# A change to a kernel

A Trainium2 kernel in raw Bass. Each change is traced through the code before it is run; then its result is given, and at the end why.

## The inputs

From the reference program:

~~~python
D_MODEL = 1024
BATCH = 1
SEQ = 1024
DEPTH = 1
MEM_LEN = 256
RW_HEADS = 8
RW_HEAD_DIM = 64
RW_WIDTH = RW_HEADS * RW_HEAD_DIM
DECAY_LORA = 64
AAA_LORA = 64
GATE_LORA = 128
RW_COLS = 3 * RW_WIDTH + DECAY_LORA + AAA_LORA + GATE_LORA
GN_EPS = 64e-5
ML_HEADS = 4
ML_HEAD_DIM = 128
ML_WIDTH = ML_HEADS * ML_HEAD_DIM
ML_CONV = 4
ML_CHUNK = 64
ML_COLS = 4 * ML_WIDTH + 2 * ML_HEADS
ML_NORM_EPS = 1e-6
IN_COLS = RW_COLS + ML_COLS + 2 * D_MODEL
D_FF = 2816
FFN_HALF = 0.5
XA_HEADS = 4
XA_HEAD_DIM = D_MODEL // XA_HEADS
NORM_EPS = 1e-5
kernel_name = "hybrid_rwkv7_mlstm_macaron_memxattn"
~~~

The reference program's inputs, by name, type and shape:

~~~text
x: float32 [1, 1024, 1024]
mem: float32 [1, 256, 1024]
ffn1_norm: float32 [1, 1024]
ffn1_w_gate: float32 [1, 1024, 2816]
ffn1_w_up: float32 [1, 1024, 2816]
ffn1_w_down: float32 [1, 2816, 1024]
mix_norm: float32 [1, 1024]
w_in: float32 [1, 1024, 5896]
rw_mu: float32 [1, 1792]
rw_w0: float32 [1, 512]
rw_w2: float32 [1, 64, 512]
rw_a0: float32 [1, 512]
rw_a2: float32 [1, 64, 512]
rw_g2: float32 [1, 128, 512]
rw_k_k: float32 [1, 512]
rw_k_a: float32 [1, 512]
rw_r_k: float32 [1, 8, 64]
rw_gn_w: float32 [1, 512]
rw_gn_b: float32 [1, 512]
ml_conv_w: float32 [1, 4, 1024]
ml_conv_b: float32 [1, 1024]
ml_i_b: float32 [1, 4]
ml_f_b: float32 [1, 4]
ml_norm: float32 [1, 512]
w_up_rw: float32 [1, 512, 1024]
w_up_ml: float32 [1, 512, 1024]
w_out: float32 [1, 1024, 1024]
xa_norm: float32 [1, 1024]
mem_norm: float32 [1, 1024]
xa_wq: float32 [1, 1024, 1024]
xa_wkv: float32 [1, 1024, 2048]
xa_wo: float32 [1, 1024, 1024]
ffn2_norm: float32 [1, 1024]
ffn2_w_gate: float32 [1, 1024, 2816]
ffn2_w_up: float32 [1, 1024, 2816]
ffn2_w_down: float32 [1, 2816, 1024]
final_norm: float32 [1024]
~~~

## The kernel

This version passes the check below. Parts that the changes do not touch are left out, as marked.

~~~python
from contextlib import ExitStack, nullcontext
import numpy as np
import concourse.bass as bass
from concourse import mybir
P = 128
D = 1024
T = 1024
KD = D // P
HALF = 512
NHALF = T // HALF
MEM = 256
FF = 2816
FFC = FF // P
FF_PARTS = (8, 8, 6)
SEG = 128
NSEG = T // SEG
NH = 8
HD = 64
RC = 4
MH = 4
XH = 4
RW_UNITS = 14
ML_UNITS = 16
# ... lines 24 to 37 left out
C_ID, C_ONES, C_HONES, C_LOW, C_UP, C_UPEQ, C_LEV = (n * P for n in range(7))
C_ADD = C_LEV + LEVELS * P
# ... lines 40 to 48 stand in the diff
        ("ml_norm", 4)]
VCOL = {}
NVEC = 0
for _n, _w in VECS:
    VCOL[_n] = NVEC
    NVEC += _w
class Steps:
    def __init__(self, sem, names):
        self.sem, self.names, self.n = sem, names, len(names)
        self.where = {name: k + 1 for k, name in enumerate(names)}
        self.next = 0
        assert len(self.where) == self.n
    def sig(self, name):
        assert self.names[self.next % self.n] == name, (name, self.names[self.next % self.n])
        self.next += 1
        return self.sem, 1
    def at(self, name, it):
        return self.sem, (it + 1) * self.n + self.where[name]
L_PE, L_ACT, L_POOL = ["lora"], ["th", "ad", "tw", "ta", "gt"], ["kkr", "sq"]
# ... lines 68 to 84 left out
XP_PE, XP_ACT, XP_DVE = ["S"], ["q", "e"], ["mx", "nmx", "r", "p"]
XO_PE, XO_ACT, XO_DVE = ["T", "O"], ["pt", "hi"], ["lo"]
ROWS_SEQ, ROWS_ACT, FINAL_SEQ = 11, 2, 52
def layer_kernel(nc, a, out):
    ctx = ExitStack()
    sems = {}
    def sem(name):
        if name not in sems:
            sems[name] = ctx.enter_context(nc.semaphore(name))
        return sems[name]
    def dram(name, shape):
        return nc.dram_tensor(name, shape, F32, kind="Internal").ap()
    x_park = dram("x_park", [P, KD, T])
    zrw_d = dram("zrw_d", [RW_UNITS, P, T])
    zml_d = dram("zml_d", [ML_UNITS, P, T])
    gates_d = dram("gates_d", [2, KD, P, T])
    y_d = dram("y_d", [KD, P, T])
    base = (nc.sbuf_base + 63) // 64 * 64
    end = nc.sbuf_usable_end
    top = {}
    def place(group, after, name, shape, dt=F32):
        at = top.get(group, top[after] if after else base)
        size = int(np.prod(shape[1:])) * 4
        top[group] = at + (size + 63) // 64 * 64
        assert top[group] <= end, (group, name, top[group] - end)
        return nc.alloc_sbuf_tensor_at(name, shape, dt, offset=at)
    cst = place("small", None, "cst", [P, NCONST])
# ... lines 112 to 117 stand in the diff
    hhi = place("common", "small", "hhi", [P, KD, T], F32R)
    hlo = place("common", "small", "hlo", [P, KD, T], F32R)
# ... lines 120 to 137 stand in the diff
    ifs = place("proj", "common", "ifs", [P, T])
    zs = place("mix", "small", "zs", [P, RW_UNITS, SEG])
# ... lines 140 to 145 left out
    def mix(name, shape=(P, RC, SEG), dt=F32):
# ... lines 147 to 165 left out
        nc.alloc_sbuf_tensor_at(n, [MH, T], F32, offset=end // 64 * 64 - (7 - k) * 4096)
        for k, n in enumerate(("ifr", "brow", "nrow", "mrow", "arow", "erow", "grow")))
    assert top["mix"] <= end // 64 * 64 - 4 * 4096 and top["proj"] <= end // 64 * 64 - 7 * 4096
    yhi = place("merge", "common", "yhi", [P, KD, T], F32R)
    ylo = place("merge", "common", "ylo", [P, KD, T], F32R)
# ... lines 171 to 191 stand in the diff
    def con(col, n=P, rows=P):
        return cst[0:rows, col:col + n]
    def v1(name, k=0):
# ... lines 195 to 205 stand in the diff
    unit_used = sem("unit_used")
    act_free = sem("act_free")
    dve_free = sem("dve_free")
    phase_end = sem("phase_end")
    dve_seq = sem("dve_seq")
# ... lines 211 to 216 left out
    z_out = [sem("z_out0"), sem("z_out1")]
    silu_made = sem("silu_made")
    store = sem("store")
# ... lines 220 to 228 stand in the diff
    sg_in = [sem("sg_in0"), sem("sg_in1")]
    mg_act = Steps(sem("mg_act"), ["h0", "h1"])
    mg_dve = Steps(sem("mg_dve"), ["p0", "q0", "mo0", "l0", "p1", "q1", "mo1", "l1"])
    l_pe, l_act, l_pool = (Steps(sem(n), x) for n, x in (("l_pe", L_PE), ("l_act", L_ACT), ("l_pool", L_POOL)))
    f_pe, f_act, f_dve, f_pool = (Steps(sem(n), x) for n, x in (
        ("f_pe", F_PE), ("f_act", F_ACT), ("f_dve", F_DVE), ("f_pool", F_POOL)))
    b_pe, b_act, b_dve, b_pool = (Steps(sem(n), x) for n, x in (
        ("b_pe", B_PE), ("b_act", B_ACT), ("b_dve", B_DVE), ("b_pool", B_POOL)))
    m_pe, m_act, m_dve, m_pool = (Steps(sem(n), x) for n, x in (
        ("m_pe", M_PE), ("m_act", M_ACT), ("m_dve", M_DVE), ("m_pool", M_POOL)))
    xp_pe, xp_act, xp_dve = (Steps(sem(n), x) for n, x in (("xp_pe", XP_PE), ("xp_act", XP_ACT), ("xp_dve", XP_DVE)))
# ... lines 240 to 256 stand in the diff
            stream.append(([f"wd{f}_{part}"], KD, c_, 0))
# ... lines 258 to 260 left out
        for names, n, tiles, first in stream:
# ... lines 262 to 268 left out
        def advance(self, unit=0, act=0, dve=0, a=0, z=0, norm=0, norms=0):
            self.unit += unit
            self.act += act
            self.dve += dve
            self.a += a
            self.z += z
            self.norm += norm
            self.norms += norms
    def barrier(eng, c):
        c.phase += 1
        eng.drain().then_inc(phase_end, 1)
        eng.wait_ge(phase_end, 3 * c.phase)
    def loop(eng, n):
        return eng.Fori(0, n) if n > 1 else nullcontext(0)
# ... lines 283 to 294 left out
    def bank_act(n):
        return G[n % 2]
    def bank_dve(n):
        return G[2 + n % 2]
# ... lines 299 to 315 left out
        for names, n, tiles, first, u0 in runs():
# ... lines 317 to 329 left out
    def _(pool):
# ... lines 331 to 334 left out
        tt = nc.gpsimd.tensor_tensor
# ... lines 336 to 342 left out
        def iteration(i, front, back, more=True):
            F, B, M = f_pool, b_pool, m_pool
# ... lines 345 to 392 left out
            pool.wait_ge(*m_dve.at("y1", i))
            tt(hm[:], hm[:], vbc("ml_norm", SEG), ALU.mult).then_inc(*M.sig("y2"))
# ... lines 395 to 407 stand in the diff
                                        ALU.subtract).then_inc(split_made, 1)
            if names == ["up"]:
                pool.wait_ge(phase_end, 3 * MIX_READY)
# ... lines 411 to 417 left out
    def _(pe):
# ... lines 419 to 427 left out
        def product(bank, k, tiles, hi, lo, chunk_ready=None):
# ... lines 429 to 446 left out
        def pairs(n, first, body):
# ... lines 448 to 450 left out
                    body(i, False)
# ... lines 452 to 458 stand in the diff
                    (act_bank if by == "act" else dve_bank)(i * 2 + (count + r))
                    unit_ready(i * 2 + (c.unit + r))
# ... lines 461 to 473 stand in the diff
                last = nc.tensor.matmul(bank_dve(c.dve)[:, h, 0:cols], con(C_ONES), acc[:, h * cols:(h + 1) * cols],
                                        start=True, stop=True)
# ... lines 476 to 487 stand in the diff
                        act_bank(i * 2 + (c.act + r))
# ... lines 489 to 494 stand in the diff
                                hlo).then_inc(unit_used, 1)
                pairs(n, part == 0, body)
                c.advance(unit=2 * n, act=n, dve=n, a=n)
                def activation_chunk(t):
                    pe.wait_ge(a_lo, c.a + 2 - n + t)
                gemm(KD, "dve", tiles=n, hi=ahi, lo=alo, chunk_ready=activation_chunk)
# ... lines 501 to 509 left out
        def iteration(i, front, back, more=True):
            F, B, M = f_pe, b_pe, m_pe
# ... lines 512 to 737 left out
        def attend(i, front, back):
# ... lines 739 to 755 left out
            if back:
                pe.wait_ge(*xo_act.at("pt", j))
                pe.wait_ge(*xo_dve.at("lo", j - 1))
                for n in range(KD):
                    for m in range(2):
# ... lines 761 to 771 stand in the diff
        barrier(pe, c)
        barrier(pe, c)
# ... lines 774 to 795 stand in the diff
        act.sem_inc(act_free, credit)
        for s in (*z_out, silu_made, yr_out, ym_out):
            act.sem_inc(s, 16)
        for s in ACT_STEPS:
            act.sem_inc(s.sem, s.n)
        activation = nc.scalar.activation
        def log_exp_tables():
# ... lines 803 to 818 stand in the diff
            activation(r, ms, ACT.Ln).then_inc(act_seq, 1)
            c.seq += 1
# ... lines 821 to 853 stand in the diff
            act.wait_ge(z_out[r], (turn + 1) * 16)
# ... lines 855 to 889 stand in the diff
            act.dma_start(grow[:], ifs[MH:2 * MH, :]).then_inc(x_in, 16)
# ... lines 891 to 900 stand in the diff
                act.wait_ge(z_out[r], (c.z + 1) * 16)
        def store_output(j):
            act.wait_ge(*b_pool.at("y4", j))
            act.dma_start(y_d[0:RC].rearrange("r p t -> p r t")[:, :, bass.ds(j * SEG, SEG)], yo[:]).then_inc(yr_out, 16)
# ... lines 905 to 921 left out
        def iteration(i, front, back, more=True):
            F, B, M = f_act, b_act, m_act
# ... lines 924 to 1038 left out
        def keys_values():
# ... lines 1040 to 1044 left out
            with act.Fori(0, KD // 2) as i:
                for r in range(2):
# ... lines 1047 to 1054 stand in the diff
            if front:
                act.wait_ge(*xp_pe.at("S", i - 1))
                activation(qs[:], qT[:, :, bass.ds(i * SEG, SEG)], ACT.Copy).then_inc(*xp_act.sig("q"))
# ... lines 1058 to 1060 left out
            if front:
                act.wait_ge(*xp_dve.at("nmx", i))
                for h in range(XH):
                    last = activation(sx[:, h, :], flat(g0[:])[:, h * MEM:(h + 1) * MEM], ACT.Exp, scale=XA_SCALE,
                                      bias=mx[:, XH + h:XH + h + 1], accum_out=mx[:, 2 * XH + h:2 * XH + h + 1])
# ... lines 1066 to 1089 stand in the diff
        act.dma_start(loraw[:, 0, :], a["lora_wa"]).then_inc(x_in, 16)
        act.dma_start(loraw[:, 1, :], a["lora_g"]).then_inc(x_in, 16)
        act.wait_ge(x_in, 4 * 16)
# ... lines 1093 to 1095 left out
        act.wait_ge(ym_out, (NSEG + 1) * 16)
# ... lines 1097 to 1128 stand in the diff
        dve.sem_inc(dve_free, credit)
        dve.sem_inc(a_lo, 1)
        for s in DVE_STEPS:
            dve.sem_inc(s.sem, s.n)
        tt, ts, stt = nc.vector.tensor_tensor, nc.vector.tensor_scalar, nc.vector.scalar_tensor_tensor
        def step(ins):
            c.seq += 1
            ins.then_inc(dve_seq, 1)
# ... lines 1137 to 1153 stand in the diff
            ts(ms, src_ps, 1.0 / D, EPS, ALU.mult, ALU.add).then_inc(norm_ms, 1)
            dve.wait_ge(norm_r, c.norms + 1)
            step(stt(t, r, -0.5, r, ALU.mult, ALU.mult))
# ... lines 1157 to 1218 stand in the diff
                    for j in range(1, 4):
# ... lines 1220 to 1226 stand in the diff
            tt(flat(w[:]), flat(w[:]), flat(v[:]), ALU.mult).then_inc(*S.sig(names[1]))
            dve.wait_ge(*S.at(names[1], i))
            stt(flat(r[:]), flat(w[:]), 1.5, flat(r[:]), ALU.add, ALU.mult).then_inc(*S.sig(names[2]))
            dve.wait_ge(*S.at(names[2], i))
        def iteration(i, front, back):
            F, B, M = f_dve, b_dve, m_dve
            j = i - 1
            g0, g1, g2, m0, m1 = G[0], G[1], G[2], G[3][:, 0, :], G[3][:, 1, :]
# ... lines 1235 to 1394 left out
        def attend(i, front, back):
# ... lines 1396 to 1408 left out
                   ALU.mult).then_inc(*S.sig("p"))
# ... lines 1410 to 1433 stand in the diff
        for m in (Am, Bm, Mv, Mu, St, dec, CN):
            step(nc.vector.memset(m[:], 0.0))
        barrier(dve, c)
        pipelined(dve, iteration)
# ... lines 1438 to 1464 stand in the diff
    p, f = np.arange(P)[:, None], np.arange(P)[None, :]
# ... lines 1466 to 1494 left out
        at = 0
# ... lines 1496 to 1517 left out
    vecs = {n: g[n] if n == "final_norm" else g[n][0] for n, _ in VECS if n in g}
# ... lines 1519 to 1530 left out
~~~

## The check

Each version is built for the chip and then run in the instruction-level simulator with its race detector on. The run must end, and the outputs must be finite and agree with the reference within bounds. A version can fail by a data race, a semaphore race, a deadlock, NaN or inf, wrong values, a read of memory that it has not written, or a refusal by the build. The simulator fills memory that was never written with NaN and refuses most reads of bytes that still belong to an earlier tile.

## Change 1, to the kernel above

~~~diff
--- before.py
+++ after.py
@@ -40,9 +40,8 @@
 C_RST = C_ADD + P
 C_SEL = C_RST + RC * DEC
 C_RSC = C_SEL + MH * P
-C_ZERO = C_RSC + 1
-NCONST = C_ZERO + 1
-CONSTS = 3
+NCONST = C_RSC + 1
+CONSTS = 2
 VECS = [("ffn1_norm", 8), ("mix_norm", 8), ("xa_norm", 8), ("mem_norm", 8), ("ffn2_norm", 8), ("final_norm", 8),
         ("rw_mu", 14), ("rw_w0", 4), ("rw_a0", 4), ("rw_k_k", 4), ("rw_k_a", 4), ("rw_r_k", 4), ("rw_gn_w", 4),
         ("rw_gn_b", 4), ("conv_w0", 8), ("conv_w1", 8), ("conv_w2", 8), ("conv_w3", 8), ("conv_b", 8),
@@ -112,6 +111,8 @@
     vec = place("small", None, "vec", [P, NVEC])
     hw0 = place("small", None, "hw0", [P, 2 * RC])
     gbias = place("small", None, "gbias", [MH, 2])
+    zero = nc.alloc_sbuf_tensor_at("zero", [P, 1], F32, offset=top["small"] - 32)
+    mx = nc.alloc_sbuf_tensor_at("mx", [P, 4 * XH], F32, offset=top["small"] - 128)
     raw = place("common", "small", "raw", [P, 2, KD * P])
     whi = place("common", "small", "whi", [P, 2, KD * P], F32R)
     wlo = place("common", "small", "wlo", [P, 2, KD * P], F32R)
@@ -120,18 +121,23 @@
     xT = place("x", "common", "xT", [P, KD, T])
     ahi = place("ffn", "x", "ahi", [P, max(FF_PARTS), T], F32R)
     alo = place("ffn", "x", "alo", [P, max(FF_PARTS), T], F32R)
-    s0 = nc.alloc_sbuf_tensor_at("s0", [P, T], F32, offset=end // 64 * 64 - 8192)
-    s1 = nc.alloc_sbuf_tensor_at("s1", [P, T], F32, offset=end // 64 * 64 - 4096)
-    assert top["ffn"] <= end // 64 * 64 - 8192, top["ffn"] - end
-    def at_x(name, kib, shape):
-        at = top["x"] + kib * 1024
-        assert at + int(np.prod(shape[1:])) * 4 <= end
-        return nc.alloc_sbuf_tensor_at(name, shape, F32, offset=at)
-    nh = at_x("nh", 0, [P, 2, T])
-    nr = at_x("nr", 8, [P, T])
-    nsq = at_x("nsq", 24, [P, 2, T])
-    nt = at_x("nt", 56, [P, T])
-    nms = at_x("nms", 60, [P, T])
+    edge = end // 64 * 64
+    s0 = nc.alloc_sbuf_tensor_at("s0", [P, T], F32, offset=edge - 8192)
+    s1 = nc.alloc_sbuf_tensor_at("s1", [P, T], F32, offset=edge - 4096)
+    nrx = nc.alloc_sbuf_tensor_at("nrx", [P, T], F32, offset=edge - 12288)
+    assert top["ffn"] <= edge - 12288, top["ffn"] - edge
+    nsq = nc.alloc_sbuf_tensor_at("nsq", [P, 2, T], F32, offset=edge - 8192)
+    def inside(first, byte, name, shape, dt=F32):
+        at = top[first] + byte
+        assert at + int(np.prod(shape[1:])) * 4 <= edge
+        return nc.alloc_sbuf_tensor_at(name, shape, dt, offset=at)
+    ROW = 4 * T
+    nt_a, nms_a = inside("x", 6 * ROW, "nt_a", [P, T]), inside("x", 7 * ROW, "nms_a", [P, T])
+    nrm = inside("x", 8 * ROW, "nrm", [P, T])
+    dead = base + 4 * C_LOW
+    nt_b = nc.alloc_sbuf_tensor_at("nt_b", [P, T], F32, offset=dead)
+    nms_b = nc.alloc_sbuf_tensor_at("nms_b", [P, T], F32, offset=dead + ROW)
+    assert dead + 2 * ROW <= base + 4 * NCONST
     stg = place("proj", "common", "stg", [P, 2, T + 3])
     pd = place("proj", "common", "pd", [P, 2, T])
     po = place("proj", "common", "po", [P, 2, T])
@@ -171,21 +177,24 @@
     ysg = place("merge", "common", "ysg", [P, 2, T])
     sg = place("merge", "common", "sg", [P, 2, 2, T])
     mo = place("merge", "common", "mo", [P, 2, T])
-    qT = place("xa", "x", "qT", [P, KD, T])
-    kTx = place("xa", "x", "kTx", [P, KD, MEM])
-    vx = place("xa", "x", "vx", [P, 2, D])
-    qs = place("xa", "x", "qs", [P, KD, SEG])
-    sx = place("xa", "x", "sx", [P, XH, MEM])
-    px = place("xa", "x", "px", [P, XH, MEM])
-    pxt = place("xa", "x", "pxt", [P, XH, 2, SEG])
-    mx = place("xa", "x", "mx", [P, 4 * XH])
-    ox = place("xa", "x", "ox", [P, KD, SEG])
-    memx = at_x("memx", 12, [P, KD, MEM])
-    memq = at_x("memq", 20, [P, 2, MEM])
-    memh = at_x("memh", 22, [P, 2, MEM])
-    memhi = nc.alloc_sbuf_tensor_at("memhi", [P, KD, MEM], F32R, offset=top["x"] + 48 * 1024)
-    memlo = nc.alloc_sbuf_tensor_at("memlo", [P, KD, MEM], F32R, offset=top["x"] + 64 * 1024)
-    memr = at_x("memr", 72, [P, 3, MEM])
+    h_at = top["common"] - 2 * KD * ROW
+    def in_h(byte, name, shape, dt=F32):
+        assert byte + int(np.prod(shape[1:])) * 4 <= 2 * KD * ROW
+        return nc.alloc_sbuf_tensor_at(name, shape, dt, offset=h_at + byte)
+    KB = 1024
+    qT = in_h(0, "qT", [P, KD, T])
+    kTx = in_h(32 * KB, "kTx", [P, KD, MEM])
+    vx = in_h(40 * KB, "vx", [P, 2, D])
+    memhi = in_h(48 * KB, "memhi", [P, KD, MEM], F32R)
+    memlo = in_h(56 * KB, "memlo", [P, KD, MEM], F32R)
+    qs = in_h(48 * KB, "qs", [P, KD, SEG])
+    sx = in_h(52 * KB, "sx", [P, XH, MEM])
+    px = in_h(56 * KB, "px", [P, XH, MEM])
+    pxt = in_h(60 * KB, "pxt", [P, XH, 2, SEG])
+    memx = nc.alloc_sbuf_tensor_at("memx", [P, KD, MEM], F32, offset=edge - 8192)
+    memq = nc.alloc_sbuf_tensor_at("memq", [P, 2, MEM], F32, offset=dead)
+    memh = nc.alloc_sbuf_tensor_at("memh", [P, 2, MEM], F32, offset=dead + 2 * KB)
+    memr = nc.alloc_sbuf_tensor_at("memr", [P, 3, MEM], F32, offset=dead + 4 * KB)
     G = [nc.alloc_psum_tensor(f"G{n}", [P, NHALF, HALF], F32) for n in range(4)]
     def flat(ap):
         return ap.rearrange("p a b -> p (a b)")
@@ -195,11 +204,18 @@
         return vec[:, VCOL[name] + k:VCOL[name] + k + 1]
     def vbc(name, width):
         return vec[:, VCOL[name]:VCOL[name] + RC].unsqueeze(2).to_broadcast([P, RC, width])
-    const_loads = [(cst[:], a["consts"]), (vec[:], a["vecs"]), (gbias[:], a["gate_b"])]
+    const_loads = [(cst[:], a["consts"]), (gbias[:], a["gate_b"])]
     credit = 64
     consts_in = sem("consts_in")
     x_in = sem("x_in")
-    xc_in = [sem(f"xc_in{n}") for n in range(KD // 2)]
+    xc_in = [sem(f"xc_in{n}") for n in range(KD)]
+    vec_in = sem("vec_in")
+    nr_made = sem("nr_made")
+    f_silu = sem("f_silu")
+    f_scaled = sem("f_scaled")
+    xr_in = sem("xr_in")
+    zero_made = sem("zero_made")
+    pool_ready = sem("pool_ready")
     raw_in = [sem("raw_in0"), sem("raw_in1")]
     hi_made = sem("hi_made")
     split_made = sem("split_made")
@@ -220,9 +236,12 @@
     nsq_act = Steps(sem("nsq_act"), ["sq0", "sq1"])
     nsq_dve = Steps(sem("nsq_dve"), ["add0", "add1"])
     nh_act = Steps(sem("nh_act"), ["c0", "c1"])
-    nh_dve = Steps(sem("nh_dve"), ["h0", "h1", "l0", "l1"])
-    rp_dve = Steps(sem("rp_dve"), ["d0", "m0", "d1", "m1"])
-    cv_dve = Steps(sem("cv_dve"), [f"t{j}{r}" for r in range(2) for j in range(4)])
+    nh_dve = Steps(sem("nh_dve"), ["l0", "l1"])
+    mh_act = Steps(sem("mh_act"), ["c0", "c1"])
+    mh_dve = Steps(sem("mh_dve"), ["h0", "h1", "l0", "l1"])
+    rp_dve = Steps(sem("rp_dve"), [f"{x}{r}" for r in range(2) for x in "sdm"])
+    cv_dve = Steps(sem("cv_dve"), [f"{x}{r}" for r in range(2) for x in ("s", "t0", "t1", "t2", "t3")])
+    gt_dve = sem("gt_dve")
     sp_in = [sem("sp_in0"), sem("sp_in1")]
     sp_act = Steps(sem("sp_act"), ["c0", "c1"])
     sp_dve = Steps(sem("sp_dve"), ["l0", "l1"])
@@ -240,17 +259,17 @@
     xo_pe, xo_act, xo_dve = (Steps(sem(n), x) for n, x in (("xo_pe", XO_PE), ("xo_act", XO_ACT), ("xo_dve", XO_DVE)))
     zs_in, zm_in = sem("zs_in"), sem("zm_in")
     yr_out, ym_out = sem("yr_out"), sem("ym_out")
-    ACT_STEPS = (nsq_act, nh_act, sp_act, mg_act, l_act, f_act, b_act, m_act, xp_act, xo_act)
-    DVE_STEPS = (nsq_dve, nh_dve, rp_dve, cv_dve, sp_dve, mg_dve, f_dve, b_dve, m_dve, xp_dve, xo_dve)
+    ACT_STEPS = (nsq_act, nh_act, mh_act, sp_act, mg_act, l_act, f_act, b_act, m_act, xp_act, xo_act)
+    DVE_STEPS = (nsq_dve, nh_dve, mh_dve, rp_dve, cv_dve, sp_dve, mg_dve, f_dve, b_dve, m_dve, xp_dve, xo_dve)
     PE_STEPS = (l_pe, f_pe, b_pe, m_pe, xp_pe, xo_pe)
     POOL_STEPS = (l_pool, f_pool, b_pool, m_pool)
-    MIX_FREE, MIX_READY, MIX_DONE = 2, 3, 4
+    MIX_FREE, MIX_READY, MIX_DONE = 1, 2, 3
     stream = []
     for f in (1, 2):
         if f == 2:
             stream += [(["rw_in"], RW_UNITS, 8, 0), (["ml_in"], ML_UNITS, 8, 0), (["if_in"], 1, 8, 0),
-                       (["ga_in", "gb_in"], KD, 8, 0), (["up"], KD, 8, 0), (["w_out"], KD, 8, 0), (["wkv"], 2 * KD, 8, 0),
-                       (["wq"], KD, 8, 0), (["wo"], KD, 8, 0)]
+                       (["ga_in", "gb_in"], KD, 8, 0), (["up"], KD, 8, 0), (["w_out"], KD, 8, 0), (["wq"], KD, 8, 0),
+                       (["wkv"], 2 * KD, 8, 0), (["wo"], KD, 8, 0)]
         first = 0
         for part, c_ in enumerate(FF_PARTS):
             stream.append(([f"wg{f}", f"wu{f}"], c_, 8, first))
@@ -395,13 +414,14 @@
             pool.wait_ge(*M.at("y2", i))
             pool.wait_ge(ym_out, i * 16 + 16)
             tt(myo[:], hm[:], zm[:, 12:16, :], ALU.mult).then_inc(*M.sig("y3"))
-        pool.wait_ge(consts_in, CONSTS * 16)
+        nc.gpsimd.memset(zero[:], 0.0).then_inc(zero_made, 1)
+        pool.wait_ge(zero_made, 1)
         for names, n, tiles, first, u0 in runs():
             w, total = tiles * P, n * len(names)
             def split(k, u, turn):
                 pool.wait_ge(unit_used, u + (credit - 1))
                 pool.wait_ge(raw_in[k], turn * 16)
-                nc.gpsimd.tensor_tensor(whi[:, k, 0:w], raw[:, k, 0:w], cst[:, C_ZERO:C_ZERO + 1].to_broadcast([P, w]),
+                nc.gpsimd.tensor_tensor(whi[:, k, 0:w], raw[:, k, 0:w], zero[:].to_broadcast([P, w]),
                                         ALU.add).then_inc(hi_made, 1)
                 pool.wait_ge(hi_made, u + (credit + 1))
                 nc.gpsimd.tensor_tensor(wlo[:, k, 0:w], raw[:, k, 0:w], whi[:, k, 0:w].bitcast(F32),
@@ -452,7 +472,7 @@
             else:
                 with loop(pe, n // 2 if n > 1 else 1) as i:
                     body(i, False)
-        def gemm(n, by, tiles=8, hi=hhi, lo=hlo, chunk_ready=None):
+        def gemm(n, by, tiles=8, hi=hhi, lo=hlo, chunk_ready=None, after_first=None):
             count = c.act if by == "act" else c.dve
             def body(i, first):
                 for r in range(min(n, 2)):
@@ -461,13 +481,15 @@
                     bank = (bank_act if by == "act" else bank_dve)(count + r)
                     product(bank, (c.unit + r) % 2, range(tiles), hi, lo,
                             chunk_ready if first and r == 0 else None).then_inc(unit_used, 1)
+                    if first and r == 0 and after_first:
+                        after_first()
             pairs(n, chunk_ready, body)
             c.advance(unit=n, act=n if by == "act" else 0, dve=n if by == "dve" else 0)
-        def norm(acc, width, squares=4):
-            c.sq += squares
-            c.norm += 4
+        def norm(acc, width):
+            c.sq += 4
             c.norms += 1
             pe.wait_ge(*nsq_dve.at("add1", c.sq - 1))
+            pe.wait_ge(consts_in, CONSTS * 16)
             dve_bank(c.dve)
             cols = min(width, HALF)
             for h in range(width // cols):
@@ -476,12 +498,8 @@
             last.then_inc(norm_sum, 1)
             c.dve += 1
         def norm_chunk(t):
-            pe.wait_ge(*nh_dve.at(f"l{t % 2}", c.norm - 4 + t // 2))
-        def arrive():
-            c.phase += 1
-            pe.drain().then_inc(phase_end, 1)
-        def ffn():
-            norm(nt, T)
+            pe.wait_ge(*nh_dve.at(f"l{t % 2}", c.norm + t // 2))
+        def ffn(nt):
             for part, n in enumerate(FF_PARTS):
                 def body(i, first):
                     for r in range(2):
@@ -489,6 +507,9 @@
                         unit_ready(i * 4 + (c.unit + 2 * r))
                         product(bank_act(c.act + r), (c.unit + 2 * r) % 2, range(KD), hhi, hlo,
                                 norm_chunk if first and r == 0 else None).then_inc(unit_used, 1)
+                        if first and r == 0:
+                            norm(nt, T)
+                            c.norm += 4
                         dve_bank(i * 2 + (c.dve + r))
                         unit_ready(i * 4 + (c.unit + 2 * r + 1))
                         product(bank_dve(c.dve + r), (c.unit + 2 * r + 1) % 2, range(KD), hhi,
@@ -761,11 +782,9 @@
                         last = nc.tensor.matmul(flat(g2[:])[:, n * P:(n + 1) * P], vx[:, m, n * P:(n + 1) * P],
                                                 pxt[:, n // 2, m, :], start=m == 0, stop=m == 1)
                 last.then_inc(*xo_pe.sig("O"))
-        pe.wait_ge(consts_in, CONSTS * 16)
-        ffn()
-        norm(nt, T)
-        arrive()
-        gemm(RW_UNITS, "act", chunk_ready=norm_chunk)
+        ffn(nt_a[:])
+        gemm(RW_UNITS, "act", chunk_ready=norm_chunk, after_first=lambda: norm(nt_a[:], T))
+        c.norm += 4
         gemm(ML_UNITS, "act")
         gemm(1, "act")
         gemm(2 * KD, "act")
@@ -774,22 +793,21 @@
         pipelined(pe, iteration, ahead)
         barrier(pe, c)
         merge()
-        pe.wait_ge(*mg_dve.at("l1", 3))
-        barrier(pe, c)
-        gemm(2, "dve")
+        def merged_chunk(t):
+            pe.wait_ge(*mg_dve.at(f"l{t % 2}", t // 2))
+        gemm(KD, "dve", chunk_ready=merged_chunk)
+        gemm(4, "act", hi=ahi, lo=alo, chunk_ready=norm_chunk, after_first=lambda: norm(nt_b[:], T))
+        c.norm += 4
         norm(memr[:, 2, :], MEM)
-        gemm(KD - 2, "dve")
-        pe.wait_ge(*nh_dve.at("l1", c.norm - 1))
-        norm(nt, T)
+        gemm(KD - 4, "act", hi=ahi, lo=alo)
+        pe.wait_ge(*mh_dve.at("l1", 3))
         keys_values()
-        arrive()
-        gemm(KD, "act", chunk_ready=norm_chunk)
         barrier(pe, c)
         pipelined(pe, attend)
         barrier(pe, c)
-        gemm(KD, "dve")
-        ffn()
-        norm(nt, T)
+        gemm(KD, "dve", hi=ahi, lo=alo)
+        ffn(nt_b[:])
+        norm(nt_b[:], T)
     @block.scalar
     def _(act):
         c = Count()
@@ -803,16 +821,23 @@
             nc.scalar.preload_act_table_set("natural_log_exp_and_others")
         def output_ready(u):
             act.wait_ge(unit_used, u + (credit + 1))
-        def squares(src, sq, residual=False, first=0, chunks=KD):
-            with loop(act, chunks // 2) as i:
-                for n in range(2):
-                    if residual:
-                        act.wait_ge(dve_free, i * 2 + (c.dve + n + 1 + credit))
-                    act.wait_ge(*nsq_dve.at(f"add{n}", i + (c.sq - 1)))
-                    activation(sq[:, n, :], src[:, i * 2 + (first + n), :], ACT.Square).then_inc(*nsq_act.sig(f"sq{n}"))
-            c.sq += chunks // 2
-            if residual:
-                c.advance(unit=chunks, dve=chunks)
+        def split_chunks(gain, hi, ready, park=False):
+            for k in range(KD):
+                ready(k)
+                x_ = xT[:, k, :]
+                if park:
+                    act.dma_start(x_park[:, k, :], x_).then_inc(store, 16)
+                if gain:
+                    activation(hi[:, k, :], x_, ACT.Copy, scale=v1(gain, k)).then_inc(*nh_act.sig(f"c{k % 2}"))
+                act.wait_ge(*nsq_dve.at(f"add{k % 2}", c.sq + k // 2 - 1))
+                activation(nsq[:, k % 2, :], x_, ACT.Square).then_inc(*nsq_act.sig(f"sq{k % 2}"))
+            c.sq += 4
+            c.norm += 4 if gain else 0
+        def residual(gain, hi, park=False):
+            def ready(k):
+                act.wait_ge(dve_free, c.dve + k + 1 + credit)
+            split_chunks(gain, hi, ready, park)
+            c.advance(unit=KD, dve=KD)
         def norm_root(ms, r):
             log_exp_tables()
             act.wait_ge(norm_ms, c.norms + 1)
@@ -821,33 +846,28 @@
             act.wait_ge(act_seq, c.seq)
             activation(r, r, ACT.Exp, scale=-0.5).then_inc(norm_r, 1)
             c.advance(norms=1, dve=1)
-        def norm_part(i, n, h, hi):
-            act.wait_ge(*nh_dve.at(f"h{n}", i + c.norm))
-            activation(hi[:, i * 2 + n, :], h[:, n, :], ACT.Copy).then_inc(*nh_act.sig(f"c{n}"))
-        def norm(ms, r, h, hi):
-            norm_root(ms, r)
-            if hi is not None:
-                with act.Fori(0, KD // 2) as i:
-                    for n in range(2):
-                        norm_part(i, n, h, hi)
-            c.advance(norm=4)
-        def norm_x(hi=hhi):
-            norm(nms[:], nr[:], nh, hi)
-        def ffn():
-            norm_x()
+        def mem_norm():
+            for k in range(KD):
+                act.wait_ge(*nsq_dve.at(f"add{k % 2}", c.sq + k // 2 - 1))
+                activation(memq[:, k % 2, :], memx[:, k, :], ACT.Square).then_inc(*nsq_act.sig(f"sq{k % 2}"))
+            c.sq += 4
+            norm_root(memr[:, 0, :], memr[:, 1, :])
+            for k in range(KD):
+                act.wait_ge(*mh_dve.at(f"h{k % 2}", k // 2))
+                activation(memhi[:, k, :], memh[:, k % 2, :], ACT.Copy).then_inc(*mh_act.sig(f"c{k % 2}"))
+        def ffn(gain, hi, nms, park=False):
+            norm_root(nms, nrx[:])
             for n in FF_PARTS:
                 with loop(act, n // 2) as i:
                     for r in range(2):
-                        output_ready(i * 4 + (c.unit + 2 * r))
-                        act.wait_ge(dve_free, i * 2 + (c.dve + r + credit))
-                        act.wait_ge(*nh_dve.at("l1", c.norm - 1))
-                        activation(s0[:], flat(bank_act(c.act + r)[:]), ACT.Silu).then_inc(act_free, 1)
+                        act.wait_ge(act_free, i * 2 + (c.act + r + 1 + credit))
+                        activation(s0[:], s0[:], ACT.Silu).then_inc(f_silu, 1)
                         act.wait_ge(dve_free, i * 2 + (c.dve + r + 1 + credit))
                         activation(ahi[:, i * 2 + r, :], s1[:], ACT.Copy).then_inc(a_hi, 1)
                 c.advance(unit=2 * n, act=n, dve=n, a=n)
                 if n != FF_PARTS[-1]:
                     c.advance(unit=KD, dve=KD)
-            squares(xT, nsq, residual=True)
+            residual(gain, hi, park)
         def store_z(dst, r, turn):
             act.dma_start(dst, po[:, r, :]).then_inc(z_out[r], 16)
         def po_free(r, turn):
@@ -855,35 +875,30 @@
         def project_rw():
             with act.Fori(0, RW_UNITS // 2) as i:
                 for r in range(2):
-                    output_ready(i * 2 + (c.unit + r))
-                    act.wait_ge(*rp_dve.at(f"m{r}", i - 1))
-                    activation(stg[:, r, 3:3 + T], flat(bank_act(c.act + r)[:]), ACT.Copy).then_inc(act_free, 1)
                     act.wait_ge(*rp_dve.at(f"m{r}", i))
                     store_z(zrw_d[i * 2 + r], r, 0)
             c.advance(unit=RW_UNITS, act=RW_UNITS, z=RW_UNITS // 2)
         def project_ml():
             with act.Fori(0, MH) as i:
                 for r in range(2):
-                    output_ready(i * 2 + (c.unit + r))
-                    act.wait_ge(*cv_dve.at(f"t3{r}", i - 1))
-                    activation(stg[:, r, 3:3 + T], flat(bank_act(c.act + r)[:]), ACT.Copy).then_inc(act_free, 1)
                     act.wait_ge(*cv_dve.at(f"t3{r}", i))
                     po_free(r, i + c.z)
                     activation(po[:, r, :], pd[:, r, :], ACT.Silu).then_inc(silu_made, 1)
                     act.wait_ge(silu_made, i * 2 + (r + 1 + 16))
                     store_z(zml_d[i * 2 + r], r, 0)
             c.advance(unit=2 * MH, act=2 * MH, z=MH)
-            for first, func in ((2 * MH, ACT.Copy), (3 * MH, ACT.Sigmoid)):
-                with act.Fori(0, MH // 2) as i:
-                    for r in range(2):
-                        output_ready(i * 2 + (c.unit + r))
-                        po_free(r, i + c.z)
-                        activation(po[:, r, :], flat(bank_act(c.act + r)[:]), func).then_inc(act_free, 1)
-                        act.wait_ge(act_free, i * 2 + (c.act + r + 1 + credit))
-                        store_z(zml_d[i * 2 + (first + r)], r, 0)
-                c.advance(unit=MH, act=MH, z=MH // 2)
-            output_ready(c.unit)
-            activation(ifs[:], flat(bank_act(c.act)[:]), ACT.Copy).then_inc(act_free, 1)
+            with act.Fori(0, MH // 2) as i:
+                for r in range(2):
+                    act.wait_ge(act_free, i * 2 + (c.act + r + 1 + credit))
+                    store_z(zml_d[i * 2 + (2 * MH + r)], r, 0)
+            c.advance(unit=MH, act=MH, z=MH // 2)
+            with act.Fori(0, MH // 2) as i:
+                for r in range(2):
+                    act.wait_ge(act_free, i * 2 + (c.act + r + 1 + credit))
+                    activation(po[:, r, :], po[:, r, :], ACT.Sigmoid).then_inc(silu_made, 1)
+                    act.wait_ge(silu_made, i * 2 + (2 * MH + r + 1 + 16))
+                    store_z(zml_d[i * 2 + (3 * MH + r)], r, 0)
+            c.advance(unit=MH, act=MH, z=MH // 2)
             c.advance(unit=1, act=1)
             act.wait_ge(act_free, c.act + credit)
             act.dma_start(ifr[:], ifs[0:MH, :]).then_inc(x_in, 16)
@@ -891,10 +906,9 @@
             mlstm_rows()
             with act.Fori(0, KD) as i:
                 for r, dst in enumerate((gates_d[0], gates_d[1])):
-                    output_ready(i * 2 + (c.unit + r))
-                    po_free(r, i + c.z)
-                    activation(po[:, r, :], flat(bank_act(c.act + r)[:]), ACT.Sigmoid).then_inc(act_free, 1)
                     act.wait_ge(act_free, i * 2 + (c.act + r + 1 + credit))
+                    activation(po[:, r, :], po[:, r, :], ACT.Sigmoid).then_inc(silu_made, 1)
+                    act.wait_ge(silu_made, i * 2 + (3 * MH + r + 1 + 16))
                     store_z(dst[i], r, 0)
             c.advance(unit=2 * KD, act=2 * KD, z=KD)
             for r in range(2):
@@ -1047,8 +1061,7 @@
                     output_ready(i * 2 + (c.unit + r))
                     activation(vx[:, :, bass.ds((i * 2 + r) * P, P)], bank_act(c.act + r)[:, :, 0:P],
                                ACT.Copy).then_inc(act_free, 1)
-                    norm_part(i, r, nh, hhi)
-            c.advance(unit=KD, act=KD, norm=4)
+            c.advance(unit=KD, act=KD)
         def attend(i, front, back):
             g0, g1, g2, g3 = G
             j = i - 1
@@ -1066,24 +1079,19 @@
                 last.then_inc(*xp_act.sig("e"))
             if back:
                 act.wait_ge(*xo_pe.at("O", j))
-                activation(hhi[:, :, bass.ds(j * SEG, SEG)], flat(g2[:]).rearrange("p (k t) -> p k t", k=KD),
+                activation(ahi[:, :, bass.ds(j * SEG, SEG)], flat(g2[:]).rearrange("p (k t) -> p k t", k=KD),
                            ACT.Copy).then_inc(*xo_act.sig("hi"))
-        for n in range(KD // 2):
-            act.dma_start(xT[:, 2 * n:2 * n + 2, :], a["x"][:, 2 * n:2 * n + 2, :]).then_inc(xc_in[n], 16)
+        act.dma_start(vec[:], a["vecs"]).then_inc(vec_in, 16)
+        for k in range(KD):
+            act.dma_start(xT[:, k, :], a["x"][:, k, :]).then_inc(xc_in[k], 16)
         for dst, src in const_loads:
             act.dma_start(dst, src).then_inc(consts_in, 16)
-        for k in range(KD):
-            act.wait_ge(xc_in[k // 2], 16)
-            act.wait_ge(*nsq_dve.at(f"add{k % 2}", k // 2 - 1))
-            activation(nsq[:, k % 2, :], xT[:, k, :], ACT.Square).then_inc(*nsq_act.sig(f"sq{k % 2}"))
-        c.sq += 4
-        act.wait_ge(consts_in, CONSTS * 16)
-        ffn()
-        act.wait_ge(dve_free, c.dve + credit)
-        act.dma_start(x_park, xT[:]).then_inc(store, 16)
-        norm_x()
-        act.wait_ge(store, 16)
-        barrier(act, c)
+        act.wait_ge(vec_in, 16)
+        def x_loaded(k):
+            act.wait_ge(xc_in[k], 16)
+        split_chunks("ffn1_norm", hhi, x_loaded)
+        ffn("mix_norm", hhi, nms_a[:], park=True)
+        norm_root(nms_a[:], nrm[:])
         project_rw()
         project_ml()
         barrier(act, c)
@@ -1097,32 +1105,27 @@
         barrier(act, c)
         split_load(y_d, yhi)
         merge()
-        barrier(act, c)
+        act.wait_ge(unit_used, c.unit + credit)
+        for k in range(KD):
+            act.dma_start(xT[:, k, :], x_park[:, k, :]).then_inc(xc_in[k], 16)
+        residual("xa_norm", ahi)
+        norm_root(nms_b[:], nrx[:])
+        act.wait_ge(nr_made, 1)
         act.dma_start(memx[:], a["mem"]).then_inc(x_in, 16)
-        act.dma_start(xT[:], x_park).then_inc(x_in, 16)
-        act.wait_ge(x_in, 6 * 16)
-        squares(memx, memq)
-        squares(xT, nsq, residual=True, chunks=2)
-        norm(memr[:, 0, :], memr[:, 1, :], memh, memhi)
-        squares(xT, nsq, residual=True, first=2, chunks=KD - 2)
-        norm_root(nms[:], nr[:])
+        act.wait_ge(x_in, 5 * 16)
+        mem_norm()
+        c.advance(unit=KD, act=KD)
         keys_values()
-        barrier(act, c)
-        with act.Fori(0, KD // 2) as i:
-            for r in range(2):
-                output_ready(i * 2 + (c.unit + r))
-                activation(qT[:, i * 2 + r, :], flat(bank_act(c.act + r)[:]), ACT.Copy).then_inc(act_free, 1)
-        c.advance(unit=KD, act=KD)
         barrier(act, c)
         pipelined(act, attend)
         barrier(act, c)
-        squares(xT, nsq, residual=True)
-        ffn()
-        norm_x(None)
+        residual("ffn2_norm", hhi)
+        ffn(None, None, nms_b[:])
+        norm_root(nms_b[:], nrx[:])
         for k in range(KD):
             act.wait_ge(dve_seq, FINAL_SEQ + k + 1)
             act.dma_start(out[k], xT[:, k, :]).then_inc(store, 16)
-        act.wait_ge(store, (1 + KD) * 16)
+        act.wait_ge(store, 2 * KD * 16)
     @block.vector
     def _(dve):
         c = Count()
@@ -1137,17 +1140,42 @@
             dve.wait_ge(dve_seq, c.seq)
         def output_ready(u):
             dve.wait_ge(unit_used, u + (credit + 1))
-        def add_squares(i, n, sq, t):
-            dve.wait_ge(*nsq_act.at(f"sq{n}", i + c.sq))
-            dve.wait_ge(*(nsq_dve.at("add0", i + c.sq) if n else nsq_dve.at("add1", i + (c.sq - 1))))
+        def add_squares(k, sq, t):
+            n, it = k % 2, c.sq + k // 2
+            dve.wait_ge(*nsq_act.at(f"sq{n}", it))
+            dve.wait_ge(*(nsq_dve.at("add0", it) if n else nsq_dve.at("add1", it - 1)))
             tt(t, t, sq[:, n, :], ALU.add).then_inc(*nsq_dve.sig(f"add{n}"))
-        def squares(sq, t):
+        def split_chunk(k, gain, hi, lo, t):
+            if gain:
+                dve.wait_ge(*nh_act.at(f"c{k % 2}", c.norm + k // 2))
+                stt(lo[:, k, :], xT[:, k, :], v1(gain, k), hi[:, k, :].bitcast(F32), ALU.mult,
+                    ALU.subtract).then_inc(*nh_dve.sig(f"l{k % 2}"))
+            add_squares(k, nsq, t)
+        def split_chunks(gain, hi, lo, t, ready):
             step(nc.vector.memset(t, 0.0))
-            with dve.Fori(0, KD // 2) as i:
-                for n in range(2):
-                    add_squares(i, n, sq, t)
+            for k in range(KD):
+                ready(k)
+                split_chunk(k, gain, hi, lo, t)
             c.sq += 4
-        def norm(gain, src, width, ms, r, t, h, hi, lo):
+            c.norm += 4 if gain else 0
+        def residual(scale, gain, hi, lo, t, loaded=None):
+            def ready(k):
+                output_ready(c.unit + k)
+                if loaded:
+                    loaded(k)
+                x_ = xT[:, k, :]
+                stt(x_, flat(bank_dve(c.dve + k)[:]), scale, x_, ALU.mult, ALU.add).then_inc(dve_free, 1)
+                dve.wait_ge(dve_free, c.dve + k + 1 + credit)
+            split_chunks(gain, hi, lo, t, ready)
+            c.advance(unit=KD, dve=KD)
+        def partial(scale):
+            with loop(dve, KD // 2) as i:
+                for r in range(2):
+                    output_ready(i * 2 + (c.unit + r))
+                    x_ = xT[:, i * 2 + r, :]
+                    stt(x_, flat(bank_dve(c.dve + r)[:]), scale, x_, ALU.mult, ALU.add).then_inc(dve_free, 1)
+            c.advance(unit=KD, dve=KD)
+        def norm_root(width, ms, r, t):
             dve.wait_ge(norm_sum, c.norms + 1)
             src_ps = bank_dve(c.dve)
             src_ps = flat(src_ps[:]) if width == T else src_ps[:, 0, 0:width]
@@ -1157,62 +1185,69 @@
             step(tt(t, t, ms, ALU.mult))
             step(stt(r, t, 1.5, r, ALU.add, ALU.mult))
             dve.sem_inc(dve_free, 1)
-            if hi is not None:
-                with dve.Fori(0, KD // 2) as i:
-                    for n in range(2):
-                        dve.wait_ge(*nh_dve.at(f"l{n}", i + (c.norm - 1)))
-                        col = VCOL[gain] + n
-                        stt(h[:, n, :], src[:, i * 2 + n, :], vec[:, bass.ds(i * 2 + col, 1)], r, ALU.mult,
-                            ALU.mult).then_inc(*nh_dve.sig(f"h{n}"))
-                    for n in range(2):
-                        dve.wait_ge(*nh_act.at(f"c{n}", i + c.norm))
-                        tt(lo[:, i * 2 + n, :], h[:, n, :], hi[:, i * 2 + n, :].bitcast(F32),
-                           ALU.subtract).then_inc(*nh_dve.sig(f"l{n}"))
-            c.advance(norm=4, norms=1, dve=1)
-        def norm_x(gain, hi=hhi):
-            norm(gain, xT, T, nms[:], nr[:], nt[:], nh, hi, hlo)
-        def residual(scale, last=True, first=0, chunks=KD):
-            if last and first == 0:
-                step(nc.vector.memset(nt[:], 0.0))
-            with loop(dve, chunks // 2) as i:
-                for r in range(2):
-                    output_ready(i * 2 + (c.unit + r))
-                    x_ = xT[:, i * 2 + (first + r), :]
-                    stt(x_, flat(bank_dve(c.dve + r)[:]), scale, x_, ALU.mult, ALU.add).then_inc(dve_free, 1)
-                    if last:
-                        add_squares(i, r, nsq, nt[:])
-            c.advance(unit=chunks, dve=chunks)
-            c.sq += chunks // 2 if last else 0
-        def ffn(gain):
-            norm_x(gain)
+            c.advance(norms=1, dve=1)
+        def mem_norm():
+            ms, r, t = (memr[:, n, :] for n in range(3))
+            for k in range(KD):
+                add_squares(k, memq, t)
+            c.sq += 4
+            norm_root(MEM, ms, r, t)
+            for k in range(KD):
+                n = k % 2
+                dve.wait_ge(*mh_dve.at(f"l{n}", k // 2 - 1))
+                stt(memh[:, n, :], memx[:, k, :], v1("mem_norm", k), r, ALU.mult, ALU.mult).then_inc(*mh_dve.sig(f"h{n}"))
+                if n:
+                    for m in range(2):
+                        dve.wait_ge(*mh_act.at(f"c{m}", k // 2))
+                        tt(memlo[:, k - 1 + m, :], memh[:, m, :], memhi[:, k - 1 + m, :].bitcast(F32),
+                           ALU.subtract).then_inc(*mh_dve.sig(f"l{m}"))
+        def ffn(gain, hi, lo, nt, nms):
+            norm_root(T, nms, nrx[:], nt)
             for n in FF_PARTS:
                 with loop(dve, n // 2) as i:
                     for r in range(2):
-                        dve.wait_ge(act_free, i * 2 + (c.act + r + 1 + credit))
+                        output_ready(i * 4 + (c.unit + 2 * r))
+                        dve.wait_ge(dve_free, i * 2 + (c.dve + r + credit))
+                        tt(s0[:], flat(bank_act(c.act + r)[:]), nrx[:], ALU.mult).then_inc(act_free, 1)
+                        dve.wait_ge(f_silu, i * 2 + (c.a + r + 1))
+                        tt(s0[:], s0[:], nrx[:], ALU.mult).then_inc(f_scaled, 1)
                         output_ready(i * 4 + (c.unit + 2 * r + 1))
+                        dve.wait_ge(f_scaled, i * 2 + (c.a + r + 1))
                         dve.wait_ge(a_lo, i * 2 + (c.a + r + 1))
                         tt(s1[:], s0[:], flat(bank_dve(c.dve + r)[:]), ALU.mult).then_inc(dve_free, 1)
                         dve.wait_ge(a_hi, i * 2 + (c.a + r + 1))
                         tt(alo[:, i * 2 + r, :], s1[:], ahi[:, i * 2 + r, :].bitcast(F32),
                            ALU.subtract).then_inc(a_lo, 1)
                 c.advance(unit=2 * n, act=n, dve=n, a=n)
-                residual(0.5, last=n == FF_PARTS[-1])
+                if n != FF_PARTS[-1]:
+                    partial(0.5)
+            residual(0.5, gain, hi, lo, nt)
+        def evacuate(dst, n):
+            return tt(dst, flat(bank_act(n)[:]), nrm[:], ALU.mult)
         def project_rw():
             with dve.Fori(0, RW_UNITS // 2) as i:
                 for r in range(2):
-                    dve.wait_ge(act_free, i * 2 + (c.act + r + 1 + credit))
+                    output_ready(i * 2 + (c.unit + r))
+                    dve.wait_ge(*rp_dve.at(f"m{r}", i - 1))
+                    evacuate(stg[:, r, 3:3 + T], c.act + r).then_inc(*rp_dve.sig(f"s{r}"))
+                    dve.wait_ge(*rp_dve.at(f"s{r}", i))
+                    dve.sem_inc(act_free, 1)
                     tt(pd[:, r, :], stg[:, r, 2:2 + T], stg[:, r, 3:3 + T], ALU.subtract).then_inc(*rp_dve.sig(f"d{r}"))
                     dve.wait_ge(*rp_dve.at(f"d{r}", i))
                     dve.wait_ge(z_out[r], (i + 1) * 16)
                     stt(po[:, r, :], pd[:, r, :], vec[:, bass.ds(i * 2 + (VCOL["rw_mu"] + r), 1)], stg[:, r, 3:3 + T],
                         ALU.mult, ALU.add).then_inc(*rp_dve.sig(f"m{r}"))
-            c.advance(unit=RW_UNITS, act=RW_UNITS)
+            c.advance(unit=RW_UNITS, act=RW_UNITS, z=RW_UNITS // 2)
         def project_ml():
             with dve.Fori(0, MH) as i:
                 for r in range(2):
-                    dve.wait_ge(act_free, i * 2 + (c.act + r + 1 + credit))
+                    output_ready(i * 2 + (c.unit + r))
                     def w(name):
                         return vec[:, bass.ds(i * 2 + (VCOL[name] + r), 1)]
+                    dve.wait_ge(*cv_dve.at(f"t3{r}", i - 1))
+                    evacuate(stg[:, r, 3:3 + T], c.act + r).then_inc(*cv_dve.sig(f"s{r}"))
+                    dve.wait_ge(*cv_dve.at(f"s{r}", i))
+                    dve.sem_inc(act_free, 1)
                     dve.wait_ge(silu_made, i * 2 + 16)
                     ts(pd[:, r, :], stg[:, r, 3:3 + T], w("conv_w0"), w("conv_b"), ALU.mult,
                        ALU.add).then_inc(*cv_dve.sig(f"t0{r}"))
@@ -1220,7 +1255,23 @@
                         dve.wait_ge(*cv_dve.at(f"t{j - 1}{r}", i))
                         stt(pd[:, r, :], stg[:, r, 3 - j:3 - j + T], w(f"conv_w{j}"), pd[:, r, :], ALU.mult,
                             ALU.add).then_inc(*cv_dve.sig(f"t{j}{r}"))
-            c.advance(unit=ML_UNITS + 1, act=ML_UNITS + 1)
+            c.advance(unit=2 * MH, act=2 * MH, z=MH)
+            with dve.Fori(0, MH) as i:
+                for r in range(2):
+                    output_ready(i * 2 + (c.unit + r))
+                    dve.wait_ge(z_out[r], (i + (c.z + 1)) * 16)
+                    evacuate(po[:, r, :], c.act + r).then_inc(act_free, 1)
+            c.advance(unit=2 * MH, act=2 * MH, z=MH)
+            output_ready(c.unit)
+            evacuate(ifs[:], c.act).then_inc(act_free, 1)
+            c.advance(unit=1, act=1)
+        def project_gates(first, n):
+            with dve.Fori(0, n) as i:
+                for r in range(2):
+                    output_ready(i * 2 + (c.unit + r))
+                    dve.wait_ge(z_out[r], (i + (c.z + 1)) * 16)
+                    evacuate(po[:, r, :], c.act + r).then_inc(act_free, 1)
+            c.advance(unit=2 * n, act=2 * n, z=n)
         def newton(S, names, r, v, w, i):
             stt(flat(w[:]), flat(r[:]), -0.5, flat(r[:]), ALU.mult, ALU.mult).then_inc(*S.sig(names[0]))
             dve.wait_ge(*S.at(names[0], i))
@@ -1410,24 +1461,25 @@
             if back:
                 dve.wait_ge(*xo_act.at("hi", j))
                 cols = bass.ds(j * SEG, SEG)
-                tt(hlo[:, :, cols], flat(g2[:]).rearrange("p (k t) -> p k t", k=KD), hhi[:, :, cols].bitcast(F32),
+                tt(alo[:, :, cols], flat(g2[:]).rearrange("p (k t) -> p k t", k=KD), ahi[:, :, cols].bitcast(F32),
                    ALU.subtract).then_inc(*xo_dve.sig("lo"))
-        squares(nsq, nt[:])
-        dve.wait_ge(consts_in, CONSTS * 16)
-        for done in xc_in:
-            dve.wait_ge(done, 16)
+        dve.wait_ge(vec_in, 16)
         step(ts(hw0[:], vec[:, VCOL["rw_w0"]:VCOL["rw_w0"] + 2 * RC], 0.5, None, ALU.mult))
-        ffn("ffn1_norm")
-        dve.wait_ge(dve_free, c.dve + credit)
-        norm_x("mix_norm")
-        barrier(dve, c)
+        def x_loaded(k):
+            dve.wait_ge(xc_in[k], 16)
+        def x_reloaded(k):
+            dve.wait_ge(xc_in[k], 2 * 16)
+        split_chunks("ffn1_norm", hhi, hlo, nt_a[:], x_loaded)
+        ffn("mix_norm", hhi, hlo, nt_a[:], nms_a[:])
+        norm_root(T, nms_a[:], nrm[:], nt_a[:])
+        dve.wait_ge(store, KD * 16)
         for r in range(2):
             step(nc.vector.memset(stg[:, r, 0:3], 0.0))
         project_rw()
-        c.z = RW_UNITS // 2 + MH + MH // 2 * 2
         project_ml()
+        project_gates(0, 1)
         mlstm_rows()
-        c.advance(unit=2 * KD, act=2 * KD)
+        project_gates(1, KD - 1)
         barrier(dve, c)
         step(nc.vector.tensor_copy(idr[:].rearrange("p (n t) -> p n t", n=RC),
                                    con(C_ID).unsqueeze(1).to_broadcast([P, RC, P])))
@@ -1438,27 +1490,30 @@
         barrier(dve, c)
         split_load(yhi, ylo)
         merge()
-        barrier(dve, c)
-        dve.wait_ge(x_in, 6 * 16)
-        squares(memq, memr[:, 2, :])
-        residual(1.0, chunks=2)
-        norm("mem_norm", memx, MEM, memr[:, 0, :], memr[:, 1, :], memr[:, 2, :], memh, memhi, memlo)
-        residual(1.0, first=2, chunks=KD - 2)
+        residual(1.0, "xa_norm", ahi, alo, nt_b[:], x_reloaded)
+        norm_root(T, nms_b[:], nrx[:], nt_b[:])
+        step(nc.vector.memset(memr[:, 2, :], 0.0))
+        dve.sem_inc(nr_made, 1)
+        def queries(first, n):
+            for k in range(first, first + n):
+                output_ready(c.unit)
+                tt(qT[:, k, :], flat(bank_act(c.act)[:]), nrx[:], ALU.mult).then_inc(act_free, 1)
+                c.advance(unit=1, act=1)
+        queries(0, 2)
+        dve.wait_ge(x_in, 5 * 16)
+        mem_norm()
+        queries(2, KD - 2)
         c.advance(unit=2 * KD, act=2 * KD)
-        norm_x("xa_norm")
-        barrier(dve, c)
-        c.advance(unit=KD, act=KD)
         barrier(dve, c)
         pipelined(dve, attend)
         barrier(dve, c)
-        residual(1.0)
-        ffn("ffn2_norm")
-        dve.wait_ge(dve_free, c.dve + credit)
-        norm_x("final_norm", None)
+        residual(1.0, "ffn2_norm", hhi, hlo, nt_b[:])
+        ffn(None, None, None, nt_b[:], nms_b[:])
+        norm_root(T, nms_b[:], nrx[:], nt_b[:])
         assert c.seq == FINAL_SEQ, c.seq
         for k in range(KD):
             x_ = xT[:, k, :]
-            stt(x_, x_, v1("final_norm", k), nr[:], ALU.mult, ALU.mult).then_inc(dve_seq, 1)
+            stt(x_, x_, v1("final_norm", k), nrx[:], ALU.mult, ALU.mult).then_inc(dve_seq, 1)
     ctx.close()
 def constants():
     c = np.zeros((P, NCONST), np.float32)
~~~

### Trace

1. Diff, in order.
 - Constants: C_ZERO dropped, CONSTS 3 to 2.
 - SBUF: `zero` and `mx` go into the tail of "small"; `nrx`, `nsq`, `s0`, `s1` sit at the edge; `nt_a`, `nms_a`, `nrm` lie in ahi/alo; `nt_b`, `nms_b` and the mem scratch lie in dead cst columns.
 - Attention buffers move into the hhi/hlo area.
 - Semaphores: eight xc_in, vec_in, nr_made, f_silu, f_scaled, zero_made; new Steps mh_*, and "s" steps in rp_dve and cv_dve.
 - Phases: MIX_* lowered by one; wq is streamed before wkv.
 - Pool: memset of zero.
 - PE: norm after the first product, some barriers removed, wq before keys_values.
 - ACT and DVE: the norm scale is applied after the product; DVE now evacuates most act banks and increments act_free.

2. Small placement. hw0 is 32 bytes padded to 64, gbias 8 padded to 64. So hw0 starts at top-128 and gbias at top-64. `zero` at top-32 is in gbias padding. `mx` (64 bytes) covers top-128 to top-64, hence hw0. Printed uses of mx are in attend, after the mixing and its barriers; hw0 is a mixing constant. Pool writes zero and waits zero_made before its broadcast read. Closed.

3. Phases. PE: two barriers before the pipeline and one after, giving 1, 2, 3. DVE: after project_gates, after the memsets, after the pipeline. Each matches MIX_FREE, READY, DONE = 1, 2, 3. Around attend all three engines have two more.

4. Constants. DVE and ACT no longer wait consts_in. PE does (2*16) before its ones matmul; norm_sum then orders DVE, and norm_ms orders ACT. vec has vec_in on both. gbias is used later than that chain. Closed.

5. Scratch overlays in ahi. nt_a and nms_a are at x+24K and x+28K, which are ahi chunks 6 and 7. The last FF part has 6 chunks, so its down product leaves both alone; nrm is alo chunk 0, written after all eight residual outputs. nsq shares bytes with s0 and s1: a residual Square follows dve_free, which follows the down product, which follows a_lo. proj ends at common+28736, while nrm starts at common+65536; the rows start at edge-28K, at least x+48K, since `top["ffn"] <= edge - 12288`. Closed.

6. FFN arithmetic. s0 = gate*nrx, Silu, s0*nrx, then times the raw up product: right. f_silu has no credit and the wait is c.a+r+1, from 1 upward. Copy with a [P,1] scale: the Trainium skill's ScalarE page allows a pointer scale; the builder's treatment is not printed.

7. Park and reload. Eight parks give store = 128, and DVE waits `KD * 16` before stg overwrites xT. Reload follows `unit_used, c.unit + credit`, after all "up" products. DVE waits 2*16 on xc_in[k]. Final store is 256 = 2*KD*16. FINAL_SEQ: the printed steps are 1+5+18+1+2+1+7 = 35, the same as 1+6+18+2+1+7 = 35 before.

8. Projection. po writes by DVE wait z_out at 12*16 for c.z = 11; the silu_made thresholds 2*MH and 3*MH match 8 and 12 earlier increments. Closed.

9. Merge area. ahi overlays ylo; alo overlays ysg, sg, mo. Writes to them come after a w_out output, which needed every merged chunk. memq and memh overlay nt_b, memr overlays nms_b; ACT waits nr_made, incremented after norm_root. memhi and memlo overlay the tail of hlo, no longer read. PE waits `mh_dve.at("l1", 3)`. Closed.

10. The wq section. PE runs `gemm(4, "act", ...)` and then the mem norm; DVE runs queries(0, 2), then mem_norm, then queries(2, 6). Call the wq products A..A+7. The two act banks alternate. Products 2 and 3 can run once queries 0 and 1 are freed, so no deadlock if product n needs n-1 frees. The bank helper is left out, but a threshold of n frees would stop product 3 for good, so n-1 is the workable reading: wait act_free >= credit+n-1.

11. Who increments act_free next? In queries, DVE: `tt(qT[:, k, :], flat(bank_act(c.act)[:]), nrx[:], ALU.mult).then_inc(act_free, 1)`. In keys_values, ACT: `activation(vx..., ACT.Copy).then_inc(act_free, 1)` after only `output_ready`. The old code had ACT on both sides and a barrier between them; here nothing printed lies between. Is the handover ordered?

12. By hand. The first wkv product has n = A+8 and needs A+7 frees: queries 0 to 6. The wait on mh l1 is no help, since mem_norm precedes queries(2, 6) on DVE. So product A+8 can run in its bank while DVE still reads product A+7 in the other. It increments unit_used, and ACT, whose c.act is already advanced by KD, evacuates it and adds one to act_free. No printed wait makes ACT follow DVE's query 7.

13. PE's next wait, for product A+9, asks for credit+A+8. This should mean that query 7 has been read, as A+9 reuses that bank. Seven query increments plus ACT's one meet it equally. The DVE and ACT increments are unordered, so the wait can be met by the wrong one, and PE would then overwrite the bank that DVE reads. Lines 1040 to 1044 of ACT's keys_values and PE's version are left out; a hidden wait there is possible, but the old order would not have needed one.

14. Other mixed increments: within the projections only DVE adds to act_free; up to merge there are barriers; after merge every chunk is awaited. dve_free stays with DVE.

15. Weighing. Layout, counts and phases close. The handover of act_free from DVE to ACT at wq to wkv does not: a detector of ambiguous increments should object there whatever the timing, ahead of the bank overwrite, which needs a late DVE. The forecast is a semaphore race. What remains uncertain is the unprinted lines of keys_values.

Verdict before the run: it fails with a semaphore race (chance of passing: 35 in 100).

### Result

The version failed with a semaphore race.

~~~text
SemaphoreRace: Activation (I-9015) increments semaphore 122:act_free from 149 to 150 and is not ordered after PE (I-6076)'s wait for it >= 149, which can be met by DVE (I-10684) (incremented it to 149) and also by this update: on hardware the wait may pass after either.
~~~

## Trying a fix

Step 13 found this: DVE's last query takes `act_free` to 149, ACT's first `keys_values` copy takes it to 150, and PE's wait for 149 accepts either. ACT must follow all the queries; one wait before `keys_values()` covers every later increment.

~~~diff
--- before.py
+++ after.py
@@ -1116,4 +1116,5 @@
         mem_norm()
         c.advance(unit=KD, act=KD)
+        act.wait_ge(act_free, c.act + credit)
         keys_values()
         barrier(act, c)
~~~

After the advance, `c.act + credit` should be 149, DVE's last query count, so ACT's increments follow those that PE's wait counted. No cycle appears: ACT has finished `mem_norm` by then, and the last queries need only PE products and DVE. Bank and step counts stay unchanged. The main risk is a second fault in attention or the second FFN, which the stopped run may have hidden; their printed overlays and counts close. Chance of passing: 82 in 100.

The patched version passed the check.

The run confirms that ordering ACT behind DVE's last query is enough for the check; the patched version was not run on a chip. The patch cures the fault. It gives up only the overlap of ACT's first wkv copy with the end of the queries, and keeps the rest of change 1. The forecast's 149 for `c.act + credit` rests partly on left-out merge lines, and the message's count fits it.

## Why change 1 failed

The rule: for a wait for at least a count, an uncounted increment is safe if it is ordered after the wait, or after the increments that the wait counted. ACT's first wkv increment was neither.

In the passing kernel ACT made both the wkv and wq increments, in its own order, with a barrier between.

A chip could be harmed (not run). PE would write the bank that DVE still reads; the Trainium skill's PSUM page reports `PSUM_COLLISION` and wrong read data for this. It needs DVE to lag by a whole wkv product plus its evacuation.

The trace in hindsight. Steps 11 to 13 decided it, and they hold. With A = 77, step 13's "credit+A+8" is 64+77+8 = 149, and "Seven query increments plus ACT's one" is 141+7+1 = 149. That A counts 69 frees up to the gates and 8, likely, for `up`, whose evacuation lines are left out.

Step 10 inferred the bank threshold from the need to avoid a deadlock, since the helper is left out; the message's count agrees with it. The doubt in step 13 about a hidden wait in `keys_values` is settled: the race shows that none orders ACT after DVE. Step 14 on `up` rests on left-out lines; the patched version reports nothing there.

To carry over. When a change makes two engines increment one counting semaphore, check for each wait on it that every increment the wait does not count is ordered after the wait, or after the increments that the wait counts. An order after the increment's own matmul does not by itself give either.
